# A change to a kernel

A Trainium2 kernel in raw Bass. Each change is traced through the code before it is run; then its result is given, and at the end why.

## The inputs

From the reference program:

~~~python
D_MODEL = 1024
BATCH = 1
SEQ = 2048
DEPTH = 1
DEC_BATCH = 1
DEC_SEQ = 64
PAST_LEN = 1024
CHUNK = 64
A_HEADS = 6
A_HEAD_DIM = 64
A_WIDTH = A_HEADS * A_HEAD_DIM
A_PAST_CHUNKS = 8
A_PAST_ROWS = A_PAST_CHUNKS * CHUNK
A_BAND = A_PAST_ROWS + CHUNK
A_REL_MIN = -(CHUNK - 1)
A_REL_MAX = 128
A_REL_SIZE = A_REL_MAX - A_REL_MIN + 1
ATT_SCALE = A_HEAD_DIM ** -0.5
B_HEADS = 6
B_HEAD_DIM = 64
B_WIDTH = B_HEADS * B_HEAD_DIM
B_GROUPS = 2
B_HPG = B_HEADS // B_GROUPS
B_STATE = 128
B_CONV = 4
B_CONV_DIM = B_WIDTH + 2 * B_GROUPS * B_STATE
SSD_CHUNK = 128
C_GROUPS = 4
C_GROUP_DIM = 64
C_WIDTH = C_GROUPS * C_GROUP_DIM
C_CHUNK = 128
D_MIX = A_WIDTH + B_WIDTH + C_WIDTH
IN_SIZES = (A_WIDTH, A_WIDTH, A_WIDTH, B_WIDTH, B_CONV_DIM, B_HEADS, C_WIDTH, C_WIDTH)
N_IN = 3 * A_WIDTH + B_WIDTH + B_CONV_DIM + B_HEADS + 2 * C_WIDTH
D_FF = 2816
FFN_CONV = 3
DN_ALPHA = (2 * DEPTH) ** 0.25
DN_BETA = (8 * DEPTH) ** -0.25
LN_EPS = 1e-5
RMS_EPS = 1e-5
~~~

The reference program's inputs, by name, type and shape:

~~~text
x_prompt: float32 [1, 2048, 1024]
x_sample: float32 [1, 64, 1024]
cache_attn_k: float32 [1, 1, 512, 6, 64]
cache_attn_v: float32 [1, 1, 512, 6, 64]
state_ssm: float32 [1, 1, 6, 64, 128]
state_ssm_conv: float32 [1, 1, 3, 896]
state_ffn_conv: float32 [1, 1, 2, 5632]
ln_in_g: float32 [1024]
ln_in_b: float32 [1024]
w_in: float32 [1, 1024, 2950]
attn_rel_bias: float32 [1, 6, 192]
ssm_conv_w: float32 [1, 4, 896]
ssm_conv_b: float32 [1, 896]
ssm_dt_bias: float32 [1, 6]
ssm_a_log: float32 [1, 6]
ssm_d: float32 [1, 6]
gmlp_w: float32 [1, 4, 128, 128]
gmlp_b: float32 [1, 4, 128]
mix_norm_g: float32 [1, 1024]
w_out: float32 [1, 1024, 1024]
ln1_g: float32 [1, 1024]
ln1_b: float32 [1, 1024]
ffn_w_in: float32 [1, 1024, 5632]
ffn_conv_w: float32 [1, 3, 5632]
ffn_conv_b: float32 [1, 5632]
ffn_w_out: float32 [1, 2816, 1024]
ln2_g: float32 [1, 1024]
ln2_b: float32 [1, 1024]
~~~

## The kernel

This version passes the check below. Parts that the changes do not touch are left out, as marked.

~~~python
from contextlib import ExitStack
import concourse.bass as bass
from concourse import mybir
F32 = mybir.dt.float32
F32R = mybir.dt.float32r
ALU = mybir.AluOpType
ACT = mybir.ActivationFunctionType
P = 128
D = 1024
KD = D // P
SEQ = 2048
NSMP = 64
ROWS = SEQ + NSMP
NT = SEQ // P
CACHE = 512
HEADS = 6
HD = 64
AW = HEADS * HD
STATE = 128
XBC = AW + 4 * STATE
NXBC = XBC // P
# ... lines 22 to 29 left out
WIN = CACHE + P
# ... lines 31 to 33 left out
def wait_if(eng, sem, value):
    if not isinstance(value, int) or value > 0:
        eng.wait_ge(sem, value)
# ... lines 37 to 47 left out
    def sb(self, name, shape, dt=F32):
        return self.ctx.enter_context(self.nc.sbuf_tensor(f"{self.stage}_{name}", shape, dt))
    def here(self):
        return -(-self.nc.sbuf_base // 32) * 32
    def over(self, name, at, shape, dt=F32):
# ... lines 53 to 55 left out
    def sem(self, name):
        return self.nc.alloc_semaphore(f"{self.stage}_{name}")
# ... lines 58 to 63 left out
def make_identity(pool, ident, zero_done, ident_done):
    pool.memset(ident[:], 0.0).then_inc(zero_done, 1)
    pool.wait_ge(zero_done, 1)
    pool.affine_select(out=ident[:], in_=ident[:], compare_op=ALU.not_equal, fill=1.0, base=0,
                       pattern=[[-1, P]], channel_multiplier=1).then_inc(ident_done, 1)
def project_rows(nc, d):
    with nc.cleanup_on_exit(), ExitStack() as ctx:
        m = Place(nc, ctx, "pr")
        cols = [(V0, 512), (V0 + 512, 256), (G0, CW), (DT0, HEADS + CW)]
        at = [0, 512, 768, 1024]
# ... lines 74 to 82 left out
        ident = m.sb("ident", [P, P])
        v_out, z_out = m.sb("v_out", [P, 2, AW]), m.sb("z_out", [P, 2, AW])
        uv_out, dt_out = m.sb("uv_out", [P, 2, 2 * CW]), m.sb("dt_out", [P, 2, 8])
        ps_y, ps_t = m.ps("ps_y", [P, 2, 3, 512]), m.ps("ps_t", [P, KD, P])
        zero_done, ident_done = m.sem("zero_done"), m.sem("ident_done")
# ... lines 88 to 109 left out
        with nc.Block() as block:
# ... lines 111 to 157 left out
            def _(act):
                def weights_hi(ks):
                    for k in ks:
                        act.wait_ge(w_loaded[k], 64)
                        act.copy(w_hi[:, k, :], w_raw[:, k, :]).then_inc(w_hi_done, 1)
# ... lines 163 to 166 left out
                def hi(t, p, i):
# ... lines 168 to 173 left out
                    act.copy(xt[:, p, :, :n], ps_t[:, :, :n]).then_inc(xt_done, 1)
                    act.wait_ge(xt_done, t + 1)
                    act.copy(xt_hi[:, p, :, :n], xt[:, p, :, :n]).then_inc(hi_done, 1)
# ... lines 177 to 199 left out
            def _(dve):
# ... lines 201 to 243 left out
                def step(t, p, i):
# ... lines 245 to 253 left out
                    dve.tensor_copy(v_out[:n, p, :], ps_y[:n, p, 0, 0:AW])
                    dve.tensor_copy(dt_out[:n, p, :HEADS], ps_y[:n, p, 2, 0:HEADS]).then_inc(vdt_done, 1)
                tiles(dve, step)
            @block.tensor
            def _(pe):
                pe.wait_ge(ident_done, 1)
                def turn(t, p):
# ... lines 261 to 263 left out
                    for k in range(KD):
                        last = pe.transpose(ps_t[:, k, :n], xr[:n, p, k * P:(k + 1) * P], ident[:n, :n])
                    last.then_inc(t_done, 1)
                turn(0, 0)
                def step(t, p, i):
# ... lines 269 to 275 left out
                    outs = [(ps_y[:n, p, b, 0:w], 512 * b, w) for b, w in enumerate((512, 512, HEADS + CW))]
# ... lines 277 to 293 left out
def project_features(nc, d):
    with nc.cleanup_on_exit(), ExitStack() as ctx:
        m = Place(nc, ctx, "pf")
        GN = 304
        NG = ROWS // GN
        TAIL = SEQ - NG * GN
# ... lines 300 to 304 left out
        xt = m.sb("xt", [P, 2, KD, GN])
        xt_hi, xt_lo = m.sb("xt_hi", [P, 2, KD, GN], F32R), m.sb("xt_lo", [P, 2, KD, GN], F32R)
# ... lines 307 to 319 stand in the diff
        y_done, evac_done, qk_lo_done = m.sem("y_done"), m.sem("evac_done"), m.sem("qk_lo_done")
        halo_in_done, conv_done, tap_done, silu_done = m.sem("halo_in_done"), m.sem("conv_done"), m.sem("tap_done"), m.sem("silu_done")
        qk_stored = [m.sem("qk_stored0"), m.sem("qk_stored1")]
        xbc_stored = [m.sem("xbc_stored0"), m.sem("xbc_stored1")]
        state_stored = m.sem("state_stored")
        table_loaded, ext_done, ext_stored = m.sem("table_loaded"), m.sem("ext_done"), m.sem("ext_stored")
        def width(g):
            return ROWS - NG * GN if isinstance(g, int) and g == NG else GN
        def gcols(g):
            if isinstance(g, int):
                return slice(g * GN, g * GN + width(g))
            return bass.ds(g * GN, GN)
        def groups(eng, step):
            step(0, 0, 0)
            step(1, 1, 0)
            with eng.Fori(1, NG // 2) as i:
                step(2 * i, 0, i)
                step(2 * i + 1, 1, i)
            step(NG, 0, NG // 2)
        def half_features(e):
            return slice(e * KD // 2, (e + 1) * KD // 2)
        def scale(j):
            return HD ** -0.5 if j < NQK // 2 else 1.0
        def tail(g):
            return isinstance(g, int) and g == NG
        def xbc_count(g, j):
            return (NXBC + 1 - j % 2) // 2 * g + j // 2
        with nc.Block() as block:
            @block.sync
            def _(sp):
                for k in range(KD):
# ... lines 351 to 356 left out
                    rows = slice(k * P, (k + 1) * P)
                    sp.dma_start(w_raw[:, k % 4, 0:2 * AW], d["w_in"][rows, 0:2 * AW]).then_inc(w_loaded[k % 4], 16)
                    sp.dma_start(w_raw[:, k % 4, 2 * AW:], d["w_in"][rows, X0:X0 + XBC]).then_inc(w_loaded[k % 4], 16)
                def step(g, p, i):
                    n = width(g)
                    for j in range(NQK):
                        sp.wait_ge(qk_lo_done, NQK * g + j + 1)
                        alone(sp)
                        rows = slice(j * P, (j + 1) * P)
                        sp.dma_start(d["qk_hi"][rows, gcols(g)], qk_hi[:, j % 2, :n].bitcast(F32)).then_inc(qk_stored[j % 2], 16)
                        sp.dma_start(d["qk_lo"][rows, gcols(g)], qk_lo[:, j % 2, :n].bitcast(F32)).then_inc(qk_stored[j % 2], 16)
                    for j in range(NXBC):
                        sp.wait_ge(silu_done, NXBC * g + j + 1)
# ... lines 370 to 381 stand in the diff
            @block.gpsimd
            def _(pool):
# ... lines 384 to 396 stand in the diff
                back = bass.AP(d["rel_bias"].tensor, REL - 1, [[REL, HEADS], [-1, REL]])
                pool.dma_start(ext[:, WIN - P - 1:WIN - P - 1 + REL], back, allow_slow_non_contiguous=True).then_inc(table_loaded, 16)
                pool.wait_ge(table_loaded, 16)
                lo, hi = WIN - P - 1, WIN - P - 1 + REL
                pool.tensor_copy(ext[:, 0:lo], ext[:, lo:lo + 1].to_broadcast([HEADS, lo]))
                pool.tensor_copy(ext[:, hi:], ext[:, hi - 1:hi].to_broadcast([HEADS, WIN + P - hi])).then_inc(ext_done, 1)
                pool.wait_ge(ext_done, 1)
                pool.dma_start(d["rel_ext"], ext[:]).then_inc(ext_stored, 16)
                pool.wait_ge(ext_stored, 16)
                def step(g, p, i):
                    if not isinstance(g, int) or g + 2 <= NG:
                        pool.wait_ge(xt_lo_done, g + 2)
                        alone(pool)
# ... lines 410 to 412 left out
                with pool.Fori(1, NG // 2 - 1) as i:
                    step(2 * i, 0, i)
                    step(2 * i + 1, 1, i)
                step(NG - 2, 0, NG // 2 - 1)
            @block.scalar
            def _(act):
                for k in range(KD):
                    act.wait_ge(w_loaded[k % 4], 32 * (k // 4 + 1))
                    act.copy(w_hi[:, k, :], w_raw[:, k % 4, :]).then_inc(w_hi_done, 1)
                    if k in (0, 3):
                        ks = half_features(k // 3)
                        act.wait_ge(first_xt_loaded[k // 3], 16)
                        act.copy(xt_hi[:, 0, ks, :], xt[:, 0, ks, :]).then_inc(xt_hi_done, 1)
                def split_hi(g, p, i):
# ... lines 427 to 429 left out
                    act.copy(xt_hi[:, p, :, :n], xt[:, p, :, :n]).then_inc(xt_hi_done, 1)
                def step(g, p, i):
                    n = width(g)
                    for j in range(NQK):
# ... lines 434 to 436 left out
                        act.mul(qk_hi[:, j % 2, :n], ps_y[:, j, :n], scale(j)).then_inc(evac_done, 1)
                    if not tail(g):
                        split_hi(g + 1, 1 - p, i + p)
                    def silu(j):
                        if not (isinstance(g, int) and g == 0 and j < 2):
                            act.wait_ge(xbc_stored[j % 2], 16 * xbc_count(g, j))
                        act.wait_ge(conv_done, NXBC * g + j + 1)
                        if tail(g):
                            act.activation(conv_out[:, j % 2, :TAIL], conv[:, j % 2, :TAIL], ACT.Silu)
                            act.activation(conv_out[:, j % 2, TAIL:n], conv[:, j % 2, TAIL + 3:n + 3], ACT.Silu).then_inc(silu_done, 1)
                        else:
                            act.activation(conv_out[:, j % 2, :n], conv[:, j % 2, :n], ACT.Silu).then_inc(silu_done, 1)
                    for j in range(NXBC):
                        wait_if(act, conv_done, NXBC * g + j - (1 if j != 0 else 0) if j != 1 else NXBC * g)
                        act.wait_ge(y_done, NM * g + NQK + j + 1)
                        y = ps_y[:, (NQK + j) % 8, :n]
                        if tail(g):
                            act.copy(cin[:, j % 2, 3:3 + TAIL], y[:, :TAIL])
                            act.copy(cin[:, j % 2, TAIL + 6:n + 6], y[:, TAIL:]).then_inc(evac_done, 1)
                        else:
                            act.copy(cin[:, j % 2, 3:3 + n], y).then_inc(evac_done, 1)
                        if j >= 1:
# ... lines 459 to 464 stand in the diff
                    dve.wait_ge(w_hi_done, k + 1)
                    dve.tensor_tensor(w_lo[:, k, :], w_raw[:, k % 4, :], w_hi[:, k, :].bitcast(F32),
                                      ALU.subtract).then_inc(w_lo_done, 1)
                    if k in (0, 3):
                        ks = half_features(k // 3)
# ... lines 470 to 481 stand in the diff
                    for j in range(NQK):
                        if not (isinstance(g, int) and g == 0 and j < 2):
# ... lines 484 to 486 left out
                        dve.scalar_tensor_tensor(out=qk_lo[:, j % 2, :n], in0=ps_y[:, j, :n], scalar=scale(j),
# ... lines 488 to 491 left out
                    for j in range(NXBC):
                        u, b = NXBC * g + j, j % 2
                        c = cin[:, b]
                        nc_ = n + 3 if tail(g) else n
# ... lines 496 to 523 stand in the diff
                        pe.wait_ge(xt_lo_done, g + 2)
                    def product(j, k):
                        c = slice(j * P, (j + 1) * P)
                        last = products(pe, ps_y[:, j % 8, :n], w_hi[:, k, c], w_lo[:, k, c],
# ... lines 528 to 531 left out
                    if first:
                        for k in range(KD):
                            if k % (KD // 2) == 0:
# ... lines 535 to 540 stand in the diff
                        if j == NQK - 1:
                            wait_if(pe, qk_lo_done, NQK * g)
                        if j >= 8:
                            pe.wait_ge(qk_lo_done, NQK * g + j - 7)
# ... lines 545 to 550 stand in the diff
        self.smp = isinstance(t, int) and t == NT
        self.nb = min(t + 1, 5) if isinstance(t, int) else 5
        self.nq = NSMP if self.smp else P
        self.width = CACHE + NSMP if self.smp else self.nb * P
        self.col0 = 0 if self.smp else WIN - self.width
# ... lines 556 to 561 left out
    def key_cols(self, c, n):
        if self.smp:
            return slice(c, c + n) if c < CACHE else slice(SEQ + c - CACHE, SEQ + c - CACHE + n)
        at = self.first() * P + c
        return slice(at, at + n) if isinstance(at, int) else bass.ds(at, n)
def attention(nc, d):
    with nc.cleanup_on_exit(), ExitStack() as ctx:
        m = Place(nc, ctx, "at")
# ... lines 570 to 577 stand in the diff
        o = m.sb("o", [P, 2, AW])
        k_rows = m.sb("k_rows", [P, 5, AW])
        ps_s, ps_t, ps_o = m.ps("ps_s", [P, 2, 1024]), m.ps("ps_t", [P, 1024]), m.ps("ps_o", [P, 2, 512])
        NFIRST, REST = 3, 512
# ... lines 582 to 588 stand in the diff
        smp_loaded = m.sem("smp_loaded")
        s_done, biased, ntop_done, exp_done = m.sem("s_done"), m.sem("biased"), m.sem("ntop_done"), m.sem("exp_done")
        turned, pt_done = m.sem("turned"), m.sem("pt_done")
# ... lines 592 to 597 left out
        def tiles(eng, step, before_last=None):
# ... lines 599 to 610 left out
        def heads(eng, step, before_last=None):
# ... lines 612 to 617 left out
            tiles(eng, tile_step, before_last)
        def tile_count(b, p, each, ahead=0):
            return each * (b.t // 2 + ahead) if isinstance(b.t, int) else each // 2 * (b.t - p) + each * ahead
# ... lines 621 to 628 stand in the diff
                    n = b.nq
                    cols = tile_rows(b.t)
                    for part, at in (("qk_hi", 0), ("qk_lo", HD)):
                        dst = q_smp[at:at + HD, :, :] if b.smp else q[at:at + HD, p, :, :]
                        sp.dma_start(dst.bitcast(F32), by_head[part][:, 0:HEADS, cols]).then_inc(done, 16)
                    for part, k_part in (("qk_hi", k_hi), ("qk_lo", k_lo)):
                        for at in (0, HD):
                            sp.dma_start(k_part[at:at + HD, :, cols].bitcast(F32), by_head[part][:, HEADS:, cols]).then_inc(done, 16)
                    blk = slice(b.t, b.t + 1) if isinstance(b.t, int) else bass.ds(b.t, 1)
# ... lines 638 to 649 left out
                sp.dma_start(d["prompt_k"].rearrange("(b p) w -> p b w", p=P), k_rows[:, 0:4, :]).then_inc(rows_stored, 16)
                sp.dma_start(d["sample_k"], k_rows[:NSMP, 4, :]).then_inc(rows_stored, 16)
                sp.wait_ge(rows_stored, 32)
# ... lines 653 to 663 stand in the diff
                    for twice in range(2):
                        pool.dma_start(cache[:, k, :, twice, :], d["cache_k"][k * P:(k + 1) * P, :].rearrange(
                            "p (h f) -> p h f", h=HEADS)).then_inc(cache_loaded, 16)
# ... lines 667 to 682 left out
            def _(dve):
                dve.wait_ge(ident_done, 1)
                dve.tensor_copy(ident_r[:], ident[:, 0:HD]).then_inc(ident_r_done, 1)
                dve.wait_ge(bias_done, 1)
                def add_bias(x):
# ... lines 688 to 695 left out
                    dve.tensor_tensor_reduce(out=s[:b.nq, h % 3, :b.width], in0=ps_s[:b.nq, par, :b.width],
                                             in1=bias[:b.nq, h, b.col0:b.col0 + b.width], scale=1.0, scalar=-3e38,
# ... lines 698 to 701 left out
                def normalise(x):
# ... lines 703 to 709 left out
                    dve.tensor_scalar(o[:b.nq, p, h * HD:(h + 1) * HD], ps_o[:b.nq, par, 0:HD], inv[:b.nq, h:h + 1],
                                      None, ALU.mult).then_inc(o_done, 1)
                def take_rest(x):
# ... lines 713 to 718 left out
                    if not b.smp:
                        nr = b.nb - NFIRST
                        alone(dve)
                        ins = dve.tensor_copy(pt[:, par, NFIRST:b.nb, :], ps_t[:, REST:REST + nr * P].rearrange("p (b c) -> p b c", b=nr))
                    else:
                        dve.tensor_copy(pt[:, par, NFIRST, :NSMP], ps_t[:, REST:REST + NSMP])
                        ins = dve.tensor_copy(pt[:NSMP, par, NFIRST + 1, :NSMP], ps_t[:NSMP, REST + P:REST + P + NSMP])
# ... lines 726 to 741 left out
                for b in range(5):
                    n = P if b < 4 else NSMP
                    dve.wait_ge(rows_turned, b + 1)
                    src = ps_s[:n, b // 2, (b % 2) * 512:(b % 2) * 512 + AW] if b < 4 else ps_t[:n, 0:AW]
                    dve.tensor_copy(k_rows[:n, b, :], src).then_inc(rows_done, 1)
            @block.scalar
            def _(act):
                def exp(x):
# ... lines 750 to 752 left out
                    act.activation(s[:b.nq, h % 3, :b.width], s[:b.nq, h % 3, :b.width], ACT.Exp,
                                   bias=ntop[:b.nq, h:h + 1],
                                   accum_out=total[:b.nq, h:h + 1]).then_inc(exp_done, 1)
                def take_pt(x):
                    b, p, h = x
                    n, par = HEADS * b.t + h, h % 2
                    act.wait_ge(turned, n + 1)
                    wait_if(act, pv_done, n - 1)
# ... lines 761 to 769 stand in the diff
                        exp(nxt)
                    take_pt(cur)
                def cache_hi():
                    for h in range(HEADS):
                        act.wait_ge(cache_turned, h + 1)
                        act.copy(k_hi[:, h, 0:CACHE], ps_o[:, h % 2, :]).then_inc(cache_hi_done, 1)
                heads(act, step, cache_hi)
# ... lines 777 to 790 stand in the diff
                    if h == 0:
                        if b.smp:
# ... lines 793 to 797 left out
                    for c in range(0, b.width, 512):
                        w = min(512, b.width - c)
                        out = ps_s[:b.nq, par, c:c + w]
# ... lines 801 to 803 left out
                def turn(x):
# ... lines 805 to 808 left out
                    for k in range(b.nb):
# ... lines 810 to 814 left out
                        last = pe.transpose(ps_t[:w, at:at + b.nq], s[:b.nq, h % 3, k * P:k * P + w],
                                            ident[:b.nq, :b.nq])
                    last.then_inc(turned if b.nb <= NFIRST else rest_turned, 1)
                def out(x):
# ... lines 819 to 824 left out
                    for k in range(b.nb):
                        w = b.block_rows(k)
                        blk = b.block(k)
                        blk = blk if isinstance(blk, int) else bass.ds(blk, 1)
                        vals = v[:w, blk, h * HD:(h + 1) * HD]
                        if not isinstance(blk, int):
                            vals = vals.rearrange("p a c -> p (a c)")
                        last = pe.matmul(ps_o[:b.nq, par, 0:HD], pt[:w, par, k, :b.nq], vals, start=(k == 0), stop=(k == b.nb - 1))
# ... lines 833 to 855 left out
                for b in range(5):
                    n = P if b < 4 else NSMP
                    dst = ps_s[:n, b // 2, (b % 2) * 512:(b % 2) * 512 + AW] if b < 4 else ps_t[:n, 0:AW]
# ... lines 859 to 864 left out
def ssd_and_gmlp(nc, d):
    with nc.cleanup_on_exit(), ExitStack() as ctx:
        m = Place(nc, ctx, "sg")
        NC_ = NT + 1
        ident, upper, ones = m.sb("ident", [P, P]), m.sb("upper", [P, P]), m.sb("ones", [P, P])
# ... lines 870 to 881 left out
        rows = m.sb("rows", [P, 2, AW + 2 * STATE])
# ... lines 883 to 888 left out
        zero_done, ident_done, const_done = m.sem("zero_done"), m.sem("ident_done"), m.sem("const_done")
        small_loaded, prep, prep_done, prep_act, prep_pe = (m.sem("small_loaded"), m.sem("prep"), m.sem("prep_done"), m.sem("prep_act"),
# ... lines 891 to 915 left out
        with nc.Block() as block:
            @block.sync
            def _(sp):
                sp.dma_start(dt[:, 0:NT, :], d["dt_rows"][0:SEQ, :].rearrange("(t p) h -> p t h", p=P)).then_inc(small_loaded, 16)
                sp.dma_start(dt[:NSMP, NT, :], d["dt_rows"][SEQ:ROWS, :]).then_inc(small_loaded, 16)
                sp.dma_start(dt_bias[:], bc_row(d["ssm_dt_bias"], HEADS)).then_inc(small_loaded, 16)
                sp.dma_start(a_row[:], bc_row(d["ssm_a_log"], HEADS)).then_inc(small_loaded, 16)
                sp.dma_start(d_row[:], bc_row(d["ssm_d"], HEADS)).then_inc(small_loaded, 16)
                sp.dma_start(ws[:], d["gmlp_w"].rearrange("g i j -> i g j")).then_inc(small_loaded, 16)
                sp.dma_start(gb[:], d["gmlp_b"].rearrange("g i -> i g"), allow_slow_non_contiguous=True).then_inc(small_loaded, 16)
                sp.dma_start(st_in[:], d["state_ssm"].rearrange("(m p) n -> p m n", p=P)).then_inc(small_loaded, 16)
# ... lines 927 to 947 left out
            def _(pool):
                make_identity(pool, ident, zero_done, ident_done)
                pool.memset(ones[:], 1.0).then_inc(zero_done, 1)
                pool.wait_ge(zero_done, 2)
                pool.affine_select(out=upper[:], in_=ones[:], compare_op=ALU.is_ge, fill=0.0, base=0,
                                   pattern=[[1, P]], channel_multiplier=-1).then_inc(const_done, 1)
# ... lines 954 to 989 left out
            def _(act):
                act.wait_ge(small_loaded, 128)
# ... lines 992 to 999 left out
                def front(t, p):
# ... lines 1001 to 1005 left out
                    act.copy(rows[:n, p, :], ps_r[:n, 0:AW + 2 * STATE]).then_inc(rows_done, 1)
# ... lines 1007 to 1013 left out
                for f in range(2):
                    act.wait_ge(fin_turned, f + 1)
                    act.copy(st_out[:, f], ps_st[:, 0:AW].rearrange("p (m n) -> p m n", m=3)).then_inc(fin_done, 1)
            @block.vector
            def _(dve):
# ... lines 1019 to 1026 left out
                dve.wait_ge(small_loaded, 128)
# ... lines 1028 to 1119 left out
            def _(pe):
                pe.wait_ge(const_done, 1)
                pe.wait_ge(ident_done, 1)
                pe.wait_ge(small_loaded, 128)
# ... lines 1124 to 1129 left out
                pe.transpose(ps_off[:, 3 * P:4 * P], ws[:, 3, :], ident[:]).then_inc(prep_pe, 1)
# ... lines 1131 to 1192 left out
def mix_out(nc, d):
    with nc.cleanup_on_exit(), ExitStack() as ctx:
# ... lines 1195 to 1204 left out
        ident = m.sb("ident", [P, P])
        ps_m, ps_y, ps_t = m.ps("ps_m", [P, KD, P]), m.ps("ps_y", [P, 2, D]), m.ps("ps_t", [P, KD, P])
        zero_done, ident_done = m.sem("zero_done"), m.sem("ident_done")
        w_loaded = [m.sem(f"w_loaded{k}") for k in range(KD)]
        w_hi_done, w_lo_done, vec_loaded, g_mix_loaded = m.sem("w_hi_done"), m.sem("w_lo_done"), m.sem("vec_loaded"), m.sem("g_mix_loaded")
# ... lines 1210 to 1231 left out
        with nc.Block() as block:
            @block.sync
            def _(sp):
# ... lines 1235 to 1258 left out
                rows = slice(SEQ, ROWS)
                sp.wait_ge(y_done, NT + 1)
                sp.dma_start(d["x1_rows"][rows, :], y[:NSMP, 0, :]).then_inc(smp_stored, 16)
                sp.wait_ge(yt_done, NT + 1)
                sp.dma_start(d["x1t"][:, :, rows], yt[:, 0, :, :NSMP]).then_inc(smp_stored, 16)
                sp.wait_ge(smp_stored, 32)
            @block.gpsimd
            def _(pool):
                make_identity(pool, ident, zero_done, ident_done)
                pool.dma_start(g_mix[:], bc_row(d["mix_norm_g"], D)).then_inc(g_mix_loaded, 16)
                pool.dma_start(g_ln[:], bc_row(d["ln1_g"], D)).then_inc(vec_loaded, 16)
                pool.dma_start(b_ln[:], bc_row(d["ln1_b"], D)).then_inc(vec_loaded, 16)
# ... lines 1271 to 1288 left out
            def _(act):
# ... lines 1290 to 1297 left out
                def hi_m(t, p):
# ... lines 1299 to 1302 left out
                    act.copy(mt_hi[:, p, :, :n], ps_m[:, :, :n]).then_inc(m_hi_done, 1)
                def take_yt(t, p, i):
# ... lines 1305 to 1308 left out
                    act.copy(yt[:, p, :, :n], ps_t[:, :, :n]).then_inc(yt_done, 1)
                def weights_hi(ks):
                    for k in ks:
                        act.wait_ge(w_loaded[k], 16)
                        act.copy(w_hi[:, k, :], w_raw[:, k, :]).then_inc(w_hi_done, 1)
# ... lines 1314 to 1332 left out
            def _(dve):
# ... lines 1334 to 1363 left out
                def step(t, p, i):
# ... lines 1365 to 1388 left out
                    if isinstance(t, int) and t == 0:
                        dve.wait_ge(vec_loaded, 32)
# ... lines 1391 to 1397 left out
            def _(pe):
                pe.wait_ge(ident_done, 1)
# ... lines 1400 to 1441 left out
def ffn_up(nc, d):
    with nc.cleanup_on_exit(), ExitStack() as ctx:
# ... lines 1444 to 1449 left out
        MT = 2 * KF
# ... lines 1451 to 1471 left out
        vecs, states = m.sb("vecs", [P, 6, MT]), m.sb("states", [P, 4, MT])
        ident = m.sb("ident", [P, P])
        vec_rows, states_t = c[0:2 * MT, :, 0:P], part[0:2 * MT, 0:2, 0:P]
# ... lines 1475 to 1477 left out
        zero_done, ident_done = m.sem("zero_done"), m.sem("ident_done")
        vec_loaded, vec_turned, vec_done = m.sem("vec_loaded"), m.sem("vec_turned"), m.sem("vec_done")
# ... lines 1480 to 1487 left out
        tap0_done, tap1_done, conv_done, gate_done, h_done = (m.sem("tap0_done"), m.sem("tap1_done"), m.sem("conv_done"),
# ... lines 1489 to 1491 left out
        states_turned, states_done, states_stored = m.sem("states_turned"), m.sem("states_done"), m.sem("states_stored")
# ... lines 1493 to 1523 left out
        with nc.Block() as block:
            @block.sync
            def _(sp):
# ... lines 1527 to 1552 left out
                taps = d["ffn_conv_w"].rearrange("c (m p) -> (c m) p", p=P)
                sp.dma_start(vec_rows[:, 0, :], taps[0:2 * MT, :]).then_inc(vec_loaded, 16)
                sp.dma_start(vec_rows[0:MT, 1, :], taps[2 * MT:3 * MT, :]).then_inc(vec_loaded, 16)
                sp.dma_start(vec_rows[MT:2 * MT, 1, :], d["ffn_conv_b"].rearrange("(m p) -> m p", p=P)).then_inc(vec_loaded, 16)
                sp.dma_start(vec_rows[:, 2, :], d["state_ffn_conv"].rearrange("c (m p) -> (c m) p", p=P)).then_inc(vec_loaded, 16)
# ... lines 1558 to 1614 left out
                sp.wait_ge(states_done, 2)
                sp.dma_start(d["prompt_ffn_conv"].rearrange("c (m p) -> (c m) p", p=P), states_t[:, 0, :]).then_inc(states_stored, 16)
                sp.dma_start(d["sample_ffn_conv"].rearrange("c (m p) -> (c m) p", p=P), states_t[:, 1, :]).then_inc(states_stored, 16)
# ... lines 1618 to 1652 left out
            def _(act):
                def split_hi(q, j, p, chunk):
                    if chunk == 0:
# ... lines 1656 to 1660 left out
                        act.copy(w_hi[:, p, W_A11:W_A12 + 1], w_raw[:, p, 0].rearrange("p (a k) c -> p a k c", a=2)).then_inc(w_hi_done, 1)
                    elif chunk < 3:
# ... lines 1663 to 1666 left out
                        act.copy(w_hi[:, p, s], w_sum[:, p, s]).then_inc(w_hi_done, 1)
                    else:
                        act.copy(w_hi[:, p, W_A22], w_raw[:, p, 1, KH:]).then_inc(w_hi_done, 1)
                def split_x_hi(q, slot):
# ... lines 1671 to 1678 left out
                    act.copy(x_hi[:, slot, :, :n], xb[:, slot, :, :n]).then_inc(x_hi_done, 1)
                def tap0(q, j, which, out, src):
# ... lines 1681 to 1683 left out
                    act.activation(out, src[:, 0:n], ACT.Identity, bias=one(vecs[:, 3, :], mt), scale=one(vecs[:, 0, :], mt)).then_inc(tap0_done, 1)
# ... lines 1685 to 1692 left out
                def silu_c12(q, j):
                    u = KF * q + j
                    n = width(q)
                    act.wait_ge(conv_done, 4 * u + 3)
# ... lines 1697 to 1708 left out
                def body(q, j, p):
# ... lines 1710 to 1718 left out
                    act.copy(p1[:, :w], ps_a[:, p, :w]).then_inc(copy_done, 1)
                    if is_first(q, j):
                        act.wait_ge(vec_turned, 1)
                        act.copy(vecs[:].rearrange("p a b -> p (a b)"), ps_v[:, 0:6 * MT]).then_inc(vec_done, 1)
                        act.wait_ge(vec_done, 1)
# ... lines 1724 to 1730 left out
                    act.copy(u2[:, :w], ps_a[:, p, :w]).then_inc(copy_done, 1)
# ... lines 1732 to 1737 left out
                    act.copy(p5[:, :w], ps_c[:, p, :w]).then_inc(copy_done, 1)
# ... lines 1739 to 1742 left out
                    act.wait_ge(conv_done, 4 * u + 1)
# ... lines 1744 to 1776 left out
                act.wait_ge(states_turned, 1)
                act.copy(states_t[:, 0, :], ps_v[0:2 * MT, 0:P]).then_inc(states_done, 1)
                act.copy(states_t[:, 1, :], ps_v[0:2 * MT, P:2 * P]).then_inc(states_done, 1)
            @block.vector
            def _(dve):
# ... lines 1782 to 1814 left out
                def taps(q, j, order, out, src):
# ... lines 1816 to 1822 left out
                    dve.scalar_tensor_tensor(out=out, in0=src[:, 2:2 + n], scalar=one(vecs[:, 2, :], mt), in1=out, op0=ALU.mult,
                                             op1=ALU.add).then_inc(conv_done, 1)
                def products_h(q, j, p):
# ... lines 1826 to 1829 left out
                    dve.wait_ge(conv_done, 4 * u + 4)
# ... lines 1831 to 1848 left out
                def sample_state(q, j, order, dst, mt):
                    u = KF * q + j
                    dve.wait_ge(add_done, 3 * u + order)
                    dve.tensor_copy(dst[:, GAP:SMP], two(vecs[:, 4:6, :], mt)).then_inc(gap_done, 1)
                def body(q, j, p):
# ... lines 1854 to 1876 left out
                    if is_first(q, j):
                        dve.wait_ge(vec_done, 1)
# ... lines 1879 to 1913 left out
            def _(pe):
# ... lines 1915 to 1930 left out
                def body(q, j, p):
                    u = KF * q + j
                    wait_if(pe, conv_done, 4 * (u - 2) + 4)
# ... lines 1934 to 1936 left out
                    if is_first(q, j):
                        pe.wait_ge(ident_done, 1)
                        pe.wait_ge(vec_loaded, 64)
                        for e in range(3):
                            last = pe.transpose(ps_v[:, 2 * MT * e:2 * MT * (e + 1)], vec_rows[:, e, :], ident[0:2 * MT, 0:2 * MT])
                        last.then_inc(vec_turned, 1)
# ... lines 1943 to 1956 left out
                last.then_inc(states_turned, 1)
def ffn_down(nc, d):
    with nc.cleanup_on_exit(), ExitStack() as ctx:
# ... lines 1960 to 1970 left out
        ps_y = m.ps("ps_y", [P, 4, D])
        w_loaded = [m.sem(f"w_loaded{k}") for k in range(NRAW)]
        w_hi_done, w_lo_done, vec_loaded = m.sem("w_hi_done"), m.sem("w_lo_done"), m.sem("vec_loaded")
# ... lines 1974 to 2005 left out
        with nc.Block() as block:
            @block.sync
            def _(sp):
# ... lines 2009 to 2030 left out
                sp.dma_start(g_ln, bc_row(d["ln2_g"], D)).then_inc(vec_loaded, 16)
                sp.dma_start(b_ln, bc_row(d["ln2_b"], D)).then_inc(vec_loaded, 16)
# ... lines 2033 to 2058 left out
            def _(act):
                def hi(x):
                    act.wait_ge(h_loaded[x.slot], 16 * x.loads)
                    wait_if(act, piece_done, x.number - 2)
                    act.copy(h_hi[:, x.slot, :, :x.n], h_raw[:, x.slot, :, :x.n]).then_inc(h_hi_done, 1)
                for ks, pieces in first_pieces():
                    for k in ks:
                        act.wait_ge(w_loaded[k % NRAW], 16 * (k // NRAW + 1))
                        act.copy(w_hi[:, k, :], raw[:, k % NRAW, :]).then_inc(w_hi_done, 1)
# ... lines 2068 to 2185 left out
    d.update({name: nc.dram_tensor(name, shape, dt, kind="Internal").ap() for name, shape, dt in SCRATCH})
# ... lines 2187 to 2198 left out
~~~

## The check

Each version is built for the chip and then run in the instruction-level simulator with its race detector on. The run must end, and the outputs must be finite and agree with the reference within bounds. A version can fail by a data race, a semaphore race, a deadlock, NaN or inf, wrong values, a read of memory that it has not written, or a refusal by the build. The simulator fills memory that was never written with NaN and refuses most reads of bytes that still belong to an earlier tile.

## Change 1, to the kernel above

~~~diff
--- before.py
+++ after.py
@@ -307,13 +307,17 @@
         qk_hi, qk_lo = m.sb("qk_hi", [P, 2, GN], F32R), m.sb("qk_lo", [P, 2, GN], F32R)
         cin = m.sb("cin", [P, 2, 3 + GN])
         conv, conv_out = m.sb("conv", [P, 2, GN]), m.sb("conv_out", [P, 2, GN])
-        halo, halo_smp = m.sb("halo", [P, NXBC, 3]), m.sb("halo_smp", [P, NXBC, 3])
-        taps, shift = m.sb("taps", [P, NXBC, 4]), m.sb("shift", [P, NXBC])
+        NV = 8 * NXBC
+        ident, vec_rows, vecs = m.sb("ident", [P, P]), m.sb("vec_rows", [NV, P]), m.sb("vecs", [P, 8, NXBC])
+        taps, shift, halo_smp = vecs[:, 0:4], vecs[:, 4], vecs[:, 5:8]
+        halo, states_t = m.sb("halo", [P, 3, NXBC]), m.sb("states_t", [3 * NXBC, 2, P])
         ext = m.sb("ext", [HEADS, WIN + P])
         ps_y = m.ps("ps_y", [P, 8, 512])
         w_loaded = [m.sem(f"w_loaded{k}") for k in range(4)]
         w_hi_done, w_lo_done = m.sem("w_hi_done"), m.sem("w_lo_done")
-        small_loaded, halo_zeroed = m.sem("small_loaded"), m.sem("halo_zeroed")
+        zero_done, ident_done = m.sem("zero_done"), m.sem("ident_done")
+        vec_loaded, vec_turned, vec_done, halo_zeroed = m.sem("vec_loaded"), m.sem("vec_turned"), m.sem("vec_done"), m.sem("halo_zeroed")
+        states_turned, states_done = m.sem("states_turned"), m.sem("states_done")
         xt_loaded = [m.sem("xt_loaded0"), m.sem("xt_loaded1")]
         first_xt_loaded = [m.sem("first_xt_loaded0"), m.sem("first_xt_loaded1")]
         xt_hi_done, xt_lo_done = m.sem("xt_hi_done"), m.sem("xt_lo_done")
@@ -370,12 +374,10 @@
                         alone(sp)
                         sp.dma_start(d["xbc_t"][:, j, gcols(g)], conv_out[:, j % 2, :n]).then_inc(xbc_stored[j % 2], 16)
                 groups(sp, step)
-                sp.wait_ge(conv_done, NXBC * (NG + 1))
-                for c in range(3):
-                    sp.dma_start(d["prompt_ssm_conv"][c].rearrange("(m p) -> p m", p=P), halo[:, :, c], allow_slow_non_contiguous=True).then_inc(state_stored, 16)
-                for c in range(3):
-                    sp.dma_start(d["sample_ssm_conv"][c].rearrange("(m p) -> p m", p=P), halo_smp[:, :, c], allow_slow_non_contiguous=True).then_inc(state_stored, 16)
-                sp.wait_ge(state_stored, 16 * 6)
+                sp.wait_ge(states_done, 2)
+                sp.dma_start(d["prompt_ssm_conv"].rearrange("c (m p) -> (c m) p", p=P), states_t[:, 0, :]).then_inc(state_stored, 16)
+                sp.dma_start(d["sample_ssm_conv"].rearrange("c (m p) -> (c m) p", p=P), states_t[:, 1, :]).then_inc(state_stored, 16)
+                sp.wait_ge(state_stored, 32)
                 for p in range(2):
                     sp.wait_ge(qk_stored[p], 32 * (NQK // 2) * (NG + 1))
                     sp.wait_ge(xbc_stored[p], 16 * xbc_count(NG + 1, p))
@@ -384,13 +386,10 @@
                 def load_xt(g, p):
                     n = width(g)
                     pool.dma_start(xt[:, p, :, :n], d["xt"][:, :, gcols(g)]).then_inc(xt_loaded[p], 16)
-                for c in range(4):
-                    pool.dma_start(taps[:, :, c], d["ssm_conv_w"][c].rearrange("(m p) -> p m", p=P),
-                                   allow_slow_non_contiguous=True).then_inc(small_loaded, 16)
-                pool.dma_start(shift[:], d["ssm_conv_b"].rearrange("(m p) -> p m", p=P), allow_slow_non_contiguous=True).then_inc(small_loaded, 16)
-                for c in range(3):
-                    pool.dma_start(halo_smp[:, :, c], d["state_ssm_conv"][c].rearrange("(m p) -> p m", p=P),
-                                   allow_slow_non_contiguous=True).then_inc(small_loaded, 16)
+                pool.dma_start(vec_rows[0:4 * NXBC, :], d["ssm_conv_w"].rearrange("c (m p) -> (c m) p", p=P)).then_inc(vec_loaded, 16)
+                pool.dma_start(vec_rows[4 * NXBC:5 * NXBC, :], d["ssm_conv_b"].rearrange("(m p) -> m p", p=P)).then_inc(vec_loaded, 16)
+                pool.dma_start(vec_rows[5 * NXBC:, :], d["state_ssm_conv"].rearrange("c (m p) -> (c m) p", p=P)).then_inc(vec_loaded, 16)
+                make_identity(pool, ident, zero_done, ident_done)
                 pool.memset(halo[:], 0.0).then_inc(halo_zeroed, 1)
                 pool.wait_ge(w_hi_done, KD - 1)
                 load_xt(1, 1)
@@ -459,6 +458,9 @@
                             silu(j - 1)
                     silu(NXBC - 1)
                 groups(act, step)
+                act.wait_ge(states_turned, 1)
+                for e in range(2):
+                    act.copy(states_t[:, e, :], ps_y[0:3 * NXBC, 7, e * P:(e + 1) * P]).then_inc(states_done, 1)
             @block.vector
             def _(dve):
                 for k in range(KD):
@@ -470,12 +472,15 @@
                         dve.wait_ge(xt_hi_done, k // 3 + 1)
                         dve.tensor_tensor(xt_lo[:, 0, ks, :], xt[:, 0, ks, :], xt_hi[:, 0, ks, :].bitcast(F32),
                                           ALU.subtract).then_inc(xt_lo_done, 1)
+                    if k == 0:
+                        dve.wait_ge(vec_turned, 1)
+                        dve.tensor_copy(vecs[:].rearrange("p a b -> p (a b)"), ps_y[:, 7, 0:NV]).then_inc(vec_done, 1)
                 def split_lo(g, p):
                     n = width(g)
                     dve.wait_ge(xt_hi_done, g + 2)
                     dve.tensor_tensor(xt_lo[:, p, :, :n], xt[:, p, :, :n], xt_hi[:, p, :, :n].bitcast(F32),
                                       ALU.subtract).then_inc(xt_lo_done, 1)
-                dve.wait_ge(small_loaded, 128)
+                dve.wait_ge(vec_done, 1)
                 dve.wait_ge(halo_zeroed, 1)
                 def step(g, p, i):
                     n = width(g)
@@ -496,28 +501,31 @@
                         y = conv[:, b, :nc_]
                         dve.wait_ge(evac_done, NM * g + NQK + j + 1)
                         if tail(g):
-                            dve.tensor_copy(c[:, TAIL + 3:TAIL + 6], halo_smp[:, j, :])
-                        dve.tensor_copy(c[:, 0:3], halo[:, j, :]).then_inc(halo_in_done, 1)
+                            dve.tensor_copy(c[:, TAIL + 3:TAIL + 6], halo_smp[:, :, j])
+                        dve.tensor_copy(c[:, 0:3], halo[:, :, j]).then_inc(halo_in_done, 1)
                         if not (isinstance(g, int) and g == 0 and j < 2):
                             dve.wait_ge(silu_done, u if j == 0 else u - 1)
                         dve.wait_ge(halo_in_done, u + 1)
-                        dve.tensor_scalar(y, c[:, 0:nc_], taps[:, j, 0:1], shift[:, j:j + 1], ALU.mult,
+                        dve.tensor_scalar(y, c[:, 0:nc_], taps[:, 0, j:j + 1], shift[:, j:j + 1], ALU.mult,
                                           ALU.add).then_inc(tap_done, 1)
                         for e in (1, 2):
                             dve.wait_ge(tap_done, 3 * u + e)
-                            dve.scalar_tensor_tensor(out=y, in0=c[:, e:e + nc_], scalar=taps[:, j, e:e + 1], in1=y,
+                            dve.scalar_tensor_tensor(out=y, in0=c[:, e:e + nc_], scalar=taps[:, e, j:j + 1], in1=y,
                                                      op0=ALU.mult, op1=ALU.add).then_inc(tap_done, 1)
                         if tail(g):
-                            dve.tensor_copy(halo_smp[:, j, :], c[:, n + 3:n + 6])
-                            dve.tensor_copy(halo[:, j, :], c[:, TAIL:TAIL + 3])
+                            dve.tensor_copy(halo_smp[:, :, j], c[:, n + 3:n + 6])
+                            dve.tensor_copy(halo[:, :, j], c[:, TAIL:TAIL + 3])
                         else:
-                            dve.tensor_copy(halo[:, j, :], c[:, n:n + 3])
+                            dve.tensor_copy(halo[:, :, j], c[:, n:n + 3])
                         dve.wait_ge(tap_done, 3 * u + 3)
-                        dve.scalar_tensor_tensor(out=y, in0=c[:, 3:3 + nc_], scalar=taps[:, j, 3:4], in1=y,
+                        dve.scalar_tensor_tensor(out=y, in0=c[:, 3:3 + nc_], scalar=taps[:, 3, j:j + 1], in1=y,
                                                  op0=ALU.mult, op1=ALU.add).then_inc(conv_done, 1)
                 groups(dve, step)
             @block.tensor
             def _(pe):
+                pe.wait_ge(ident_done, 1)
+                pe.wait_ge(vec_loaded, 48)
+                pe.transpose(ps_y[:, 7, 0:NV], vec_rows[:], ident[0:NV, 0:NV]).then_inc(vec_turned, 1)
                 def step(g, p, i):
                     n = width(g)
                     if not (isinstance(g, int) and g == 0):
@@ -535,6 +543,8 @@
                                 pe.wait_ge(xt_lo_done, k // (KD // 2) + 1)
                             pe.wait_ge(w_lo_done, k + 1)
                             for j in range(8):
+                                if k == 0 and j == 7:
+                                    pe.wait_ge(vec_done, 1)
                                 product(j, k)
                     for j in range(8 if first else 0, NM):
                         wait_if(pe, evac_done, NM * g + j - 4)
@@ -545,6 +555,10 @@
                         for k in range(KD):
                             product(j, k)
                 groups(pe, step)
+                pe.wait_ge(conv_done, NXBC * (NG + 1))
+                for e, rows in enumerate((halo[:].rearrange("p a b -> p (a b)"), halo_smp.rearrange("p a b -> p (a b)"))):
+                    last = pe.transpose(ps_y[0:3 * NXBC, 7, e * P:(e + 1) * P], rows, ident[:])
+                last.then_inc(states_turned, 1)
 class Band:
     def __init__(self, t):
         self.t = t
@@ -570,8 +584,8 @@
         k_hi, k_lo, v = m.sb("k_hi", [P, HEADS, ROWS], F32R), m.sb("k_lo", [P, HEADS, ROWS], F32R), m.sb("v", [P, NT + 1, AW])
         q, q_smp = m.sb("q", [P, 2, HEADS, P], F32R), m.sb("q_smp", [P, HEADS, NSMP], F32R)
         cache = m.sb("cache", [P, 4, HEADS, 2, HD])
-        bias, bias_up = m.sb("bias", [P, HEADS, WIN]), m.sb("bias_up", [P, HEADS, WIN])
-        ident, flip, ident_r = m.sb("ident", [P, P]), m.sb("flip", [P, P]), m.sb("ident_r", [P, HD], F32R)
+        bias = m.sb("bias", [P, HEADS, WIN])
+        ident, ident_r = m.sb("ident", [P, P]), m.sb("ident_r", [P, HD], F32R)
         s = m.sb("s", [P, 3, WIN])
         pt = m.sb("pt", [P, 2, 5, P])
         top, ntop, total, inv = (m.sb("top", [P, HEADS]), m.sb("ntop", [P, HEADS]), m.sb("total", [P, HEADS]), m.sb("inv", [P, HEADS]))
@@ -582,7 +596,6 @@
         NO_REST = HEADS * NFIRST
         zero_done, ident_done, ident_r_done = m.sem("zero_done"), m.sem("ident_done"), m.sem("ident_r_done")
         bias_loaded, bias_done = m.sem("bias_loaded"), m.sem("bias_done")
-        flip_done, bias_flipped, bias_copied = m.sem("flip_done"), m.sem("bias_flipped"), m.sem("bias_copied")
         cache_loaded, cache_turned, cache_hi_done, cache_lo_done = (
             m.sem("cache_loaded"), m.sem("cache_turned"), m.sem("cache_hi_done"), m.sem("cache_lo_done"))
         loaded = [m.sem("loaded0"), m.sem("loaded1")]
@@ -621,8 +634,6 @@
         with nc.Block() as block:
             @block.sync
             def _(sp):
-                toeplitz = bass.AP(d["rel_ext"].tensor, 0, [[1, P], [WIN + P, HEADS], [1, WIN]])
-                sp.dma_start(bias_up[:], toeplitz).then_inc(bias_loaded, 16)
                 by_head = {name: d[name].rearrange("(h f) c -> f h c", f=HD) for name in ("qk_hi", "qk_lo")}
                 def load(b, p):
                     done = smp_loaded if b.smp else loaded[p]
@@ -653,11 +664,7 @@
             @block.gpsimd
             def _(pool):
                 make_identity(pool, ident, zero_done, ident_done)
-                pool.memset(flip[:], 0.0).then_inc(zero_done, 1)
-                pool.wait_ge(zero_done, 2)
-                pool.affine_select(out=flip[:], in_=flip[:], compare_op=ALU.not_equal, fill=1.0, base=1 - P,
-                                   pattern=[[1, P]], channel_multiplier=1).then_inc(flip_done, 1)
-                pool.wait_ge(bias_copied, HEADS)
+                pool.wait_ge(bias_loaded, 16)
                 pool.memset(bias[0:64, :, WIN - 64:], MASKED)
                 pool.memset(bias[64:P, :, 0:64], MASKED).then_inc(bias_done, 1)
                 for k in range(CACHE // P):
@@ -761,9 +768,8 @@
                     nf = min(b.nb, NFIRST)
                     act.copy(pt[:, par, 0:nf, :b.nq],
                              ps_t[:, 0:nf * P].rearrange("p (b c) -> p b c", b=nf)[:, :, :b.nq]).then_inc(pt_done, 1)
-                for h in range(HEADS):
-                    act.wait_ge(bias_flipped, h + 1)
-                    act.copy(bias[:, h, :], (ps_s[:, 0] if h % 2 == 0 else ps_t)[:, 0:WIN]).then_inc(bias_copied, 1)
+                backwards = bass.AP(d["rel_ext"].tensor, P - 1, [[-1, P], [WIN + P, HEADS], [1, WIN]])
+                act.dma_start(bias[:], backwards).then_inc(bias_loaded, 16)
                 exp((Band(0), 0, 0))
                 def step(prev, cur, nxt, nxt2):
                     if nxt:
@@ -777,14 +783,6 @@
             @block.tensor
             def _(pe):
                 pe.wait_ge(ident_done, 1)
-                pe.wait_ge(flip_done, 1)
-                pe.wait_ge(bias_loaded, 16)
-                for h in range(HEADS):
-                    wait_if(pe, bias_copied, h - 1)
-                    dst = ps_s[:, 0] if h % 2 == 0 else ps_t
-                    pe.matmul(dst[:, 0:512], flip[:], bias_up[:, h, 0:512], start=True, stop=True)
-                    pe.matmul(dst[:, 512:WIN], flip[:], bias_up[:, h, 512:], start=True, stop=True).then_inc(bias_flipped, 1)
-                pe.wait_ge(bias_copied, HEADS)
                 def score(x):
                     b, p, h = x
                     n, par = HEADS * b.t + h, h % 2
~~~

### Trace

1. Inventory, in diff order.
   - project_features buffers: `halo`, `halo_smp`, `taps` and `shift` become `ident`, `vec_rows` [56,128], `vecs` [128,8,7] with three views, `halo` [128,3,7] and `states_t` [21,2,128]. `small_loaded` goes; seven semaphores appear.
   - SP: six column stores become two stores after `states_done` 2.
   - Pool: eight column loads become three row loads, plus `make_identity`.
   - ACT: two copies out of bank 7 at the end.
   - DVE: one copy from bank 7 to `vecs` at k == 0; indices swapped to [:, c, j].
   - PE: a first transpose into bank 7, a `vec_done` wait before product(7, 0), and two final transposes.
   - attention: `bias_up`, `flip` and their semaphores and matmuls go; ACT loads `bias` through `backwards`.

2. Constants. NXBC = (384 + 512)/128 = 7, NV = 56, NQK = 6, NM = 13, NG = 2112 // 304 = 6. The tail has n = 288 and TAIL = 224, and the final `conv_done` is 7 * 7 = 49.

3. Space. Printed widths give `w_hi` and `w_lo` 8 * 1664 * 4 = 53,248 bytes each, and `w_raw`, indexed k % 4, 26,624. The three xt buffers take 58,368, qk 4,864, cin 2,456, conv and conv_out 4,864, ext 3,072. The sum is 206,744. The new small buffers add 512 + 512 + 224 + 84 + 1,024 = 2,356, so 209,100. The Trainium skill's SBUF page gives about 208 KiB usable. That leaves about 3,700 before small padding. The weight declarations are left out, so their sizes come from their uses. Nothing printed exceeds the limit.

4. Who fills `vec_rows`? Rows 0:28 come from `ssm_conv_w`, 28:35 from `ssm_conv_b`, 35:56 from `state_ssm_conv`: all 56 rows, all 128 columns. `pe.wait_ge(vec_loaded, 48)` is the full count of three DMAs. `ident` is complete at `ident_done`. The transpose takes [56,128] with ident[0:56, 0:56] and writes [128,56] fp32 in bank 7, which is legal.

5. Layout. Column c*7+m of `vecs` holds tap c of block m, 28+m the bias, 35+c*7+m the state. `taps[:, 0, j:j + 1]` is column j, `taps[:, 3, j:j + 1]` is 21+j, `shift[:, j:j+1]` is 28+j, and `halo_smp[:, :, j]` is 35+j, 42+j, 49+j. Each matches what the removed column loads put at [j, c].

6. Could the start deadlock? DVE at k = 0 first increments `w_lo_done` and `xt_lo_done`, then waits `vec_turned` 1. PE reaches that transpose after only pool's DMAs and identity. Pool's identity waits only on its own memset, and its `w_hi_done` wait comes later. PE then needs `w_lo_done` 1 and `xt_lo_done` 1, both already issued ahead of the DVE wait. At j == 7 PE waits `vec_done` 1, which follows the transpose. No cycle.

7. Does product(7, 0) collide with DVE's read of bank 7? Products 0 to 6 write banks 0 to 6; only j == 7 writes bank 7, behind `vec_done`. That wait is directly before the product. DVE's own first use of `vecs` sits behind `dve.wait_ge(vec_done, 1)`, so the same-engine read-after-write has its semaphore.

8. Interleaved halo columns. In a middle unit, g = 2, j = 3, u = 17, DVE reads elements 3, 10, 17 of `halo`. Unit 16 wrote 2, 9, 16. The bytes are disjoint. Would a detector working on spans object? The before version issued unordered DMAs into `taps[:, :, c]`, equally interleaved, and passed, so spans are not the criterion. For the same column a group earlier, ACT's evacuation waits `conv_done` at least u − 1 and DVE waits `evac_done`, so the unit-10 write is ordered. In the tail each j reads `halo_smp` before its own rewrite; the taps occupy other columns.

9. The end. PE waits `conv_done` 49. The last halo writes precede the last scalar_tensor_tensor on DVE. The PSUM page says VectorE's queue is strict FIFO, and it is the engine instruction itself that increments here. Bank 7's last reader is ACT's evacuation for j = 1, since (6 + 1) % 8 = 7. DVE waited for that evacuation before the convolution counted in 49, so the transposes cannot overlap it.

10. Final shapes. `halo` flattens to [128,21], as do columns 35:56 of `vecs`; with the full ident each gives [21,128]. The outputs occupy columns 0:128 and 128:256 of bank 7. The second transpose may clear written-bits, but neither accumulates. The increment is on the second; the tensor-engine page states that matmuls complete in program order. ACT waits `states_turned` 1, copies both, and SP waits `states_done` 2. Row c*7+m agrees with "c (m p) -> (c m) p".

11. Removed SP wait on `conv_done`: it guarded only the state stores, and the chain through PE and ACT replaces it. `state_stored` 32 matches two DMAs.

12. attention bias values. Before, `bias_up[p, h, w]` was rel_ext[h*768 + p + w], and flip has its one where p + col = 127, giving rel_ext[h*768 + 127 − p + w]. `backwards` starts at 127 with partition step −1, which is the same. The lowest index is 0 and the highest 127 + 3,840 + 639 = 4,606, inside 6 * 768 = 4,608. The innermost run is contiguous, and a repeating source is allowed. The reversed dimension is on the DRAM side; SBUF steps partitions normally. It yields at least 768 runs, far below 65,535 per engine.

13. Ordering of that DMA. ACT issues it with no wait before `exp`; pool waits `bias_loaded` 16, the full increment, then memsets the masks, and DVE waits `bias_done` 1. The DRAM bytes were finished behind `ext_stored` 16 in the earlier stage, whose block ends before this one. Could pool's first memset, without an increment, be missed? The pair is unchanged and the second carries the increment; the load in front is fully landed.

14. Waits removed with the flip block. PE's `bias_copied` wait protected `ps_s` and `ps_t` from the flip copies, which no longer exist. `make_identity` still waits only `zero_done` 1. No remaining printed line names `flip`, `bias_up` or the removed semaphores; lines 667 to 682 are left out.

15. Weighing. The riskiest new access is the borrowed bank 7: at the start it is closed by `pe.wait_ge(vec_done, 1)`, at the end by `pe.wait_ge(conv_done, NXBC * (NG + 1))`. The negative DRAM partition step is next, closed by the index sum in step 12. Remaining doubt is the space margin of under 4 KiB and the left-out lines. The forecast is that the version passes.

Verdict before the run: it passes the check (chance of passing: 88 in 100).

### Result

The version was refused by the build.

~~~text
ValueError: I-6110: neuron-cc cannot compile the DMA traced at kernel.py:772. Its source access pattern on rel_ext is [[-1, 128], [768, 6], [1, 640]] ([step, count] in elements, after Bass reshaped it to match the other side), starting at element 127. Dim 0 has a step of -1, and only a later dim may step backwards through DRAM. Issue one DMA for each step of dim 0, or copy in forward order and reorder afterwards (a matmul with a flipped identity reverses the partitions of finite values).
  line 2195, in kernel: r = run_bass_kernel_spmd(nc, [arrays], core_ids=[0])
~~~

## Trying a fix

The message refuses the change's `act.dma_start(bias[:], backwards)`. Its numbers are those of `backwards`: start P - 1 = 127, [-1, P] = [-1, 128], [WIN + P, HEADS] = [768, 6], [1, WIN] = [1, 640]. The first pair faces the partitions of `bias`, so dim 0 itself walks backwards through DRAM, which neuron-cc cannot compile. Step 12 checked values and bounds, but not this. A repair must put rel_ext[h*768 + 127 - r + w] in partition r without a negative leading step. Going forwards would bring back the removed flip, so one DMA per partition r, starting at P - 1 - r, keeps the change. Pool must then wait for 128 * 16 = 2048, since 16 would no longer cover the load. The other printed backward pattern, `back`, has [-1, REL] in its later dim, which is allowed.

~~~diff
--- before.py
+++ after.py
@@ -665,5 +665,5 @@
             def _(pool):
                 make_identity(pool, ident, zero_done, ident_done)
-                pool.wait_ge(bias_loaded, 16)
+                pool.wait_ge(bias_loaded, 16 * P)
                 pool.memset(bias[0:64, :, WIN - 64:], MASKED)
                 pool.memset(bias[64:P, :, 0:64], MASKED).then_inc(bias_done, 1)
@@ -769,6 +769,7 @@
                     act.copy(pt[:, par, 0:nf, :b.nq],
                              ps_t[:, 0:nf * P].rearrange("p (b c) -> p b c", b=nf)[:, :, :b.nq]).then_inc(pt_done, 1)
-                backwards = bass.AP(d["rel_ext"].tensor, P - 1, [[-1, P], [WIN + P, HEADS], [1, WIN]])
-                act.dma_start(bias[:], backwards).then_inc(bias_loaded, 16)
+                for r in range(P):
+                    shifted = bass.AP(d["rel_ext"].tensor, P - 1 - r, [[1, 1], [WIN + P, HEADS], [1, WIN]])
+                    act.dma_start(bias[r:r + 1, :, :], shifted).then_inc(bias_loaded, 16)
                 exp((Band(0), 0, 0))
                 def step(prev, cur, nxt, nxt2):
~~~

Every source step is now positive, and each partition receives the same 6 * 640 elements as `backwards` meant for it. Starts run from 127 down to 0, inside `rel_ext`. The wait for 2048 counts every increment before the masks are written. New risks are 128 DMAs outstanding on one semaphore and a one-partition destination; the build stopped while tracing attention, so a run-time fault in `project_features` may still be hidden. These weigh less than the direct cure. Chance of passing: 83 in 100.

The patched version failed with a data race.

~~~text
RaceCondition: Serialization hazard (Pool instruction with Q7 core 4 writing SBUF partitions 64-79 then Pool instruction with Q7 core 0 writing SBUF partitions 64-79): the earlier instruction is Pool instruction #41 and engine Pool is only synchronized with Pool instructions through #40 when the current instruction issues; two Q7 cores both reading, or both writing, the same 16 SBUF partitions at the same time can corrupt data and hang the Pool engine (seen on trn2 hardware). Make the Pool engine wait for the earlier instruction's completion before it issues the current one.
Earlier instruction:
I-5046 :  PL TensorScalarAffineSelect out=[dt.float32@at_ident_set:[[128, 128], [1, 128]]] in=[R[Pool_val_1065353216_5047], dt.float32@at_ident_set:[[128, 128], [1, 128]]] base=0 pattern=[[-1, 128]] channel_multiplier=1 compare_op=AluOpType.not_equal fill_value=nan  update:S[at_ident_done]++1
[cut]
~~~

### A second try, on top of the first

The run shows the first try's cause was right and its fault is gone: the build now completes, and a second fault that it hid shows. Pool instruction #41 is the affine_select on `ident` in attention's `make_identity`; its core 4 writes partitions 64-79. The message is cut before it names the current instruction, but core 0 on partitions 64-79 fits only `pool.memset(bias[64:P, :, 0:64], MASKED)` among the printed lines, since cores are counted from start partition 64. Before, `bias_copied` ordered it through PE, which had waited `ident_done`. The change removed that chain, and `bias_loaded` comes from ACT's independent DMAs. Pool must wait `ident_done` 1 before the mask memsets. In `project_features`, `ident`, `halo` and `ext` all start at partition 0, so no such slip stands there.

~~~diff
--- before.py
+++ after.py
@@ -665,4 +665,5 @@
             def _(pool):
                 make_identity(pool, ident, zero_done, ident_done)
+                pool.wait_ge(ident_done, 1)
                 pool.wait_ge(bias_loaded, 16 * P)
                 pool.memset(bias[0:64, :, WIN - 64:], MASKED)
~~~

The affine_select itself increments `ident_done`, so the wait orders Pool behind instruction #41 before either mask memset is issued. The two memsets use different partitions, 0-63 and 64-127, and need nothing between them. No deadlock can come of it, because the increment depends only on Pool's own earlier memset. What remains is a later fault that this stop hid, such as wrong values or a hazard in left-out lines. Chance of passing: 87 in 100.

The patched version passed the check.

The run confirms both patches together in the simulator; the patched version was not run on a chip. They cure both faults: each source now steps forwards, and the `ident_done` wait orders the Pool instructions. The single load becomes 128 DMAs. The first try's "Going forwards would bring back the removed flip" is false: `rel_ext` could be stored reversed and read with the negative step in a later dim. Its "the build stopped while tracing attention" is false too: the message says where the DMA was traced, but line 2195 is the call `run_bass_kernel_spmd(nc, ...)`, which receives the kernel already traced. Faults of the run could still be hidden, since nothing had been run.

## Why change 1 failed

The rule is the message's: neuron-cc cannot compile a DMA whose DRAM dim 0 steps backwards. Before the change, `toeplitz` loaded forwards and the `flip` matmul reversed the partitions. The second rule is that consecutive Pool instructions do not order the Q7 cores, which are counted from each operand's start partition. The hazard is real on trn2, and `pool.wait_ge(bias_copied, HEADS)` had closed it.

On a chip. The build refuses this version, so no program exists and nothing reaches a chip.

The trace in hindsight. Step 12 went wrong. It computed the indices correctly and then wrote: "The reversed dimension is on the DRAM side; SBUF steps partitions normally." It never asked whether a DRAM pattern may step backwards in dim 0. Bounds, contiguous runs and the descriptor count say nothing about that, and step 15 then called the step closed by the index sum.

The printed code held two hints. `back` on `rel_bias` is `[[REL, HEADS], [-1, REL]]`, with its negative step in the later dim. The removed code spent a `flip` matrix and twelve matmuls on reversing partitions, which suggests that the direct form was unavailable. Neither hint alone proves the refusal.

Steps 13 and 14 missed the second fault. Step 13 asked whether the load had landed and whether the first memset could be missed, not whether `make_identity` had ended. Step 14 listed what PE's `bias_copied` wait had protected and left out Pool's wait on the same semaphore. Following that wait back through ACT and PE shows that it also covered the end of `make_identity`, and `bias_loaded` does not.

To carry over. When a change replaces an on-chip reversal by a DMA with a negative step, check which dimension of the DRAM pattern carries that step as well as its bounds: by this message, dim 0 must not step backwards through DRAM. For each wait that goes with the old path, list everything it ordered, an engine's own earlier instructions included.
